# A change to a kernel

A Trainium2 kernel in Tile. Each change is traced through the code before it is run; then its result is given, and at the end why.

## The inputs

From the reference program:

~~~python
D_MODEL = 1024
BATCH = 1
SEQ = 512
DEPTH = 1
D_MIX = D_MODEL
MLSTM_WIDTH = D_MIX // 2
MLSTM_HEADS = 4
MLSTM_HEAD_DIM = MLSTM_WIDTH // MLSTM_HEADS
MLSTM_CHUNK = 64
CONV_WIDTH = 4
POOL_WIDTH = D_MIX - MLSTM_WIDTH
POOL_WINDOWS = (2, 4, 8, 16)
POOL_GROUPS = len(POOL_WINDOWS)
POOL_GROUP_DIM = POOL_WIDTH // POOL_GROUPS
N_IN = 4 * MLSTM_WIDTH + 2 * MLSTM_HEADS + POOL_WIDTH
N_EXPERTS = 32
TOP_K = 4
D_FF = D_MODEL
SWIGLU_LIMIT = 7.0
SWIGLU_ALPHA = 1.702
EXPERT_BLOCK = 128
EPS = 1e-5
kernel_name = "hybrid_mlstm_pool_moe_block"
_drawn_inputs = setup_inputs
def setup_inputs(seed: int = 0) -> dict:
    key = jax.random.key(seed)
    ks = jax.random.split(key, 20)
    f32 = jnp.float32
    L_, D, E, F, H = DEPTH, D_MODEL, N_EXPERTS, D_FF, MLSTM_HEADS
    nrm = lambda k, shape, s: jax.random.normal(k, shape, f32) * s
    x = jax.random.normal(ks[0], (BATCH, SEQ, D), f32)
    norm1_g = 1.0 + nrm(ks[1], (L_, D), 0.02)
    w_in = nrm(ks[2], (L_, D, N_IN), D ** -0.5)
    ig_b = nrm(ks[3], (L_, H), 0.1)
    fg_b = jnp.broadcast_to(jnp.linspace(3.0, 6.0, H, dtype=f32), (L_, H)) + nrm(ks[4], (L_, H), 0.1)
    conv_w = nrm(ks[5], (L_, CONV_WIDTH, 2 * MLSTM_WIDTH), CONV_WIDTH ** -0.5)
    head_norm_g = 1.0 + nrm(ks[6], (L_, MLSTM_WIDTH), 0.02)
    pool_w = nrm(ks[7], (L_, POOL_GROUPS, POOL_GROUP_DIM, POOL_GROUP_DIM), POOL_GROUP_DIM ** -0.5)
    pool_scale = 1.0 + nrm(ks[8], (L_, POOL_WIDTH), 0.02)
    w_out = nrm(ks[9], (L_, D_MIX, D), D_MIX ** -0.5)
    norm2_g = 1.0 + nrm(ks[10], (L_, D), 0.02)
    w_router = nrm(ks[11], (L_, D, E), D ** -0.5)
    b_router = nrm(ks[12], (L_, E), 0.01)
    w_gate = nrm(ks[13], (L_, E, D, F), D ** -0.5)
    b_gate = nrm(ks[14], (L_, E, F), 0.01)
    w_up = nrm(ks[15], (L_, E, D, F), D ** -0.5)
    b_up = nrm(ks[16], (L_, E, F), 0.01)
    w_down = nrm(ks[17], (L_, E, F, D), F ** -0.5)
    b_down = nrm(ks[18], (L_, E, D), 0.01)
    normf_g = 1.0 + nrm(ks[19], (D,), 0.02)
    return {"x": x, "norm1_g": norm1_g, "w_in": w_in, "ig_b": ig_b, "fg_b": fg_b,
            "conv_w": conv_w, "head_norm_g": head_norm_g, "pool_w": pool_w,
            "pool_scale": pool_scale, "w_out": w_out, "norm2_g": norm2_g,
            "w_router": w_router, "b_router": b_router, "w_gate": w_gate,
            "b_gate": b_gate, "w_up": w_up, "b_up": b_up, "w_down": w_down,
            "b_down": b_down, "normf_g": normf_g}
def setup_inputs(seed=0):
    import zlib
    import numpy as np
    out = dict(_drawn_inputs(seed))
    spreads = {}
    factors = {'ig_b': 64.0,
     'head_norm_g': 2.67,
     'b_router': 2.748,
     'b_gate': 25.351,
     'b_up': 26.509,
     'b_down': 24.212,
     'normf_g': 22.781,
     'pool_scale': 2.836}
    for name, (base, spread) in spreads.items():
        noise = np.random.default_rng([zlib.crc32(name.encode()), seed]).standard_normal(out[name].shape)
        drawn = base * np.exp(spread * noise) if base else spread * noise
        out[name] = __import__('jax').numpy.asarray(drawn.astype(out[name].dtype))
    for name, factor in factors.items():
        out[name] = (out[name] * factor).astype(out[name].dtype)
    return out
~~~

## The kernel

This version passes the check below.

~~~python
from contextlib import ExitStack
import concourse.bass as bass
import concourse.tile as tile
from concourse import mybir
from concourse.masks import make_identity
from concourse._compat import with_exitstack
F32 = mybir.dt.float32
FR = mybir.dt.float32r
BF = mybir.dt.bfloat16
I32 = mybir.dt.int32
U32 = mybir.dt.uint32
AF = mybir.ActivationFunctionType
OP = mybir.AluOpType
AX = mybir.AxisListType
PSUM = bass.MemoryType.PSUM
DRAM = bass.MemoryType.DRAM
S, D = 512, 1024
NT = S // 128
NK = D // 128
H, DH = 4, 128
NE = 32
WINDOWS = (2, 4, 8, 16)
EPS = 1e-5
LIMIT = 7.0
ALPHA = 1.702
NB = 4
BIG = 1048576.0
RING = (2, 2, 2)
GU_STEPS = {0: 4, NE: 1}
D_STEPS = {NE: 1}
DBG = {}
MAN = ()
@with_exitstack
def tile_block(ctx, tc, x, norm1_g, w_in, ig_b, fg_b, conv_w, head_norm_g, pool_w, pool_scale,
               w_out, norm2_g, w_router, b_router, w_gate, b_gate, w_up, b_up, w_down, b_down,
               normf_g, out):
    nc = tc.nc
    pe, act, dve, gp, sp = nc.tensor, nc.scalar, nc.vector, nc.gpsimd, nc.sync
    def dump(name, ap):
        if name in DBG:
            sp.dma_start(DBG[name], ap)
    const = ctx.enter_context(tc.tile_pool(name="const", bufs=1))
    dram = ctx.enter_context(tc.tile_pool(name="dram", bufs=1, space=DRAM))
    h2d = dram.tile([S * 4, 256], F32, name="h2d")
    yd = dram.tile([S * 4, 256], F32, name="yd")
    md = dram.tile([H, S], F32, name="md")
    ident = const.tile([128, 128], F32, name="ident")
    make_identity(nc, ident)
    ones_bf = const.tile([128, 128], BF, name="ones_bf")
    gp.memset(ones_bf, 1.0)
    upper = const.tile([128, 128], BF, name="upper")
    gp.affine_select(upper, ones_bf, pattern=[[1, 128]], compare_op=OP.is_gt, fill=0.0, base=0,
                     channel_multiplier=-1)
    iota_i = const.tile([128, 128], I32, name="iota_i")
    iota_e = const.tile([128, NE], F32, name="iota_e")
    gp.iota(iota_i[:, :NE], pattern=[[1, NE]], base=0, channel_multiplier=0)
    gp.tensor_copy(iota_e, iota_i[:, :NE])
    iota_i2 = const.tile([128, 128], I32, name="iota_i2")
    iota_s = const.tile([128, 128], F32, name="iota_s")
    gp.iota(iota_i2, pattern=[[0, 4], [1, 32]], base=0, channel_multiplier=0)
    gp.tensor_copy(iota_s, iota_i2)
    iota_i3 = const.tile([128, 128], I32, name="iota_i3")
    iota_eb = const.tile([128, 128], F32, name="iota_eb")
    gp.iota(iota_i3, pattern=[[16, 32], [1, 4]], base=0, channel_multiplier=0)
    gp.tensor_copy(iota_eb, iota_i3)
    pidx = const.tile([128, 2], I32, name="pidx")
    pcol = const.tile([128, 2], F32, name="pcol")
    gp.iota(pidx[:, 0:1], pattern=[[0, 1]], base=4, channel_multiplier=4)
    gp.iota(pidx[:, 1:2], pattern=[[0, 1]], base=0, channel_multiplier=1)
    jm4_i = const.tile([128, 1], I32, name="jm4_i")
    dve.tensor_scalar(jm4_i, pidx[:, 1:2], 5, None, op0=OP.arith_shift_right)
    gp.tensor_copy(pcol[:, 0:1], pidx[:, 0:1])
    jm4 = const.tile([128, 1], F32, name="jm4")
    dve.tensor_scalar(jm4, jm4_i, -4.0, None, op0=OP.add)
    p4 = pcol[:, 0:1]
    gates_k = const.tile([128, NT, 4], F32, name="gates_k")
    v8 = const.tile([128, NT, 8], F32, name="v8")
    masks = const.tile([128, NT, NE], BF, name="masks")
    ebk = const.tile([128, NT, 4], F32, name="ebk")
    ohs = const.tile([128, NT, 4, 128], BF, name="ohs")
    gi = const.tile([128, NE * NB], I32, name="gi")
    gs = const.tile([128, NE * NB], F32, name="gs")
    cnt = const.tile([1, NE + 1], I32, name="cnt")
    nhalf = const.tile([128, 4], F32, name="nhalf")
    gp.memset(nhalf, -0.5)
    def rstd_of(pool, src, junk):
        ssq = pool.tile([128, 1], F32, name="ssq", tag="ssq", bufs=4)
        act.activation(junk, src, AF.Square, accum_out=ssq)
        r = pool.tile([128, 1], F32, name="rs", tag="rs", bufs=4)
        gp.tensor_scalar(r, ssq, 1.0 / D, EPS, op0=OP.mult, op1=OP.add)
        gp.tensor_tensor(r, r, nhalf[:, 0:1], op=OP.pow)
        return r
    wsrc = [w[0].rearrange("e (p c) f -> e p c f", c=8) for w in (w_gate, w_up, w_down)]
    chunks = []
    for e in range(NE + 1):
        if e < NE:
            chunks += [("gu", e, i) for i in range(4)]
        if e > 0:
            chunks += [("d", e - 1, i) for i in range(2)]
    slots, W, state = [], {}, [0]
    def load_chunks(n):
        for _ in range(n):
            i = state[0]
            if i == len(chunks):
                return
            state[0] += 1
            kind, e, j = key = chunks[i]
            pool, tag = slots[i % len(slots)]
            w = W[key] = pool.tile([128, 4, D], F32, name=tag, tag=tag, bufs=1)
            if kind == "gu":
                for half in range(2):
                    sp.dma_start(w[:, 2 * half:2 * half + 2], wsrc[half][e, :, 2 * j:2 * j + 2, :])
            else:
                for half in range(2):
                    c = 4 * j + 2 * half
                    sp.dma_start(w[:, 2 * half:2 * half + 2], wsrc[2][e, :, c:c + 2, :])
    def open_pool(name, side):
        return ctx.enter_context(tc.tile_pool(name=name, bufs=1, side=side))
    def open_ring(n, side=None):
        pool = open_pool(f"ring{len(slots)}", side)
        slots.extend((pool, f"wr{len(slots) + i}") for i in range(n))
    g = dict(locals())
    open_ring(RING[0], "right")
    mixer(tc, nc, ctx, g)
    slots.extend((g["yp"], tag) for tag in ("yhi", "ylo"))
    open_ring(RING[2])
    load_chunks(2 + RING[2])
    moe(tc, nc, ctx, g)
    overflow(tc, nc, ctx, g)
    combine(tc, nc, ctx, g)
def mixer(tc, nc, ctx, g):
    pe, act, dve, gp, sp = nc.tensor, nc.scalar, nc.vector, nc.gpsimd, nc.sync
    const, ident, dump, rstd_of, x, md = (g[k] for k in ("const", "ident", "dump", "rstd_of", "x", "md"))
    w_in, w_out = g["w_in"], g["w_out"]
    with ExitStack() as cx:
        pp = cx.enter_context(tc.tile_pool(name="mxp", bufs=1, space=PSUM))
        wp = cx.enter_context(tc.tile_pool(name="wp", bufs=1))
        ci = ExitStack()
        mx = ci.enter_context(tc.tile_pool(name="mx", bufs=1))
        ip = ci.enter_context(tc.tile_pool(name="ip", bufs=1))
        cv = ExitStack()
        av = cv.enter_context(tc.tile_pool(name="av", bufs=1))
        def bank(tag, bufs):
            return pp.tile([128, 512], F32, name=tag, tag=tag, bufs=bufs)
        hhi = ip.tile([128, NK, S], FR, name="hhi")
        hlo = ip.tile([128, NK, S], FR, name="hlo")
        def piece(src):
            raw = wp.tile([128, D], F32, name="wraw", tag="wraw", bufs=4)
            k = src.shape[1]
            rv = raw.rearrange("p (k n) -> p k n", k=k)
            sp.dma_start(rv, src)
            return rv
        def split(rv):
            k = rv.shape[1]
            hi = wp.tile([128, D], FR, name="whi", tag="whi", bufs=4)
            lo = wp.tile([128, D], FR, name="wlo", tag="wlo", bufs=4)
            h3, l3 = (z.rearrange("p (k n) -> p k n", k=k) for z in (hi, lo))
            act.activation(h3, rv, AF.Copy)
            dve.tensor_tensor(l3, rv, h3.bitcast(F32), op=OP.subtract)
            return h3, l3
        def rows_piece(col, i):
            return piece(w_in[0, i * 256:(i + 1) * 256, col:col + 512].rearrange("(k p) n -> p k n", p=128))
        def cols_piece(col):
            return piece(w_in[0, :, col:col + 128].rearrange("(k p) n -> p k n", p=128))
        vs = av.tile([128, NT, H, 130], F32, name="vs")
        n1 = tc.tile_pool(name="n1", bufs=1)
        np_ = n1.__enter__()
        xt = [np_.tile([128, D], F32, name=f"x{t}") for t in range(NT)]
        ldx = lambda t: sp.dma_start(xt[t], x[0, t * 128:(t + 1) * 128, :])
        ldx(0)
        g1b = np_.tile([128, D], F32, name="g1b")
        act.dma_start(g1b, g["norm1_g"][0].partition_broadcast(128))
        wv = [rows_piece(1024, 0), rows_piece(1024, 1)]
        ldx(1)
        wv += [rows_piece(1024, 2), rows_piece(1024, 3)]
        ldx(2)
        ldx(3)
        g["load_chunks"](RING[0])
        prow = av.tile([128, 128], F32, name="prow")
        gp.memset(prow, 0.0)
        act.dma_start(prow[0:32, :], g["conv_w"][0].rearrange("w (g p) -> (w g) p", p=128))
        act.dma_start(prow[32:36, :], g["pool_scale"].rearrange("l (g p) -> (l g) p", p=128))
        igb = mx.tile([H, 2], F32, name="igb")
        act.dma_start(igb[:, 0:1], g["ig_b"].rearrange("l h -> h l"))
        act.dma_start(igb[:, 1:2], g["fg_b"].rearrange("l h -> h l"))
        wg_raw = av.tile([128, NK, 8], F32, name="wg_raw")
        act.dma_start(wg_raw, w_in[0, :, 2048:2056].rearrange("(k p) n -> p k n", p=128))
        hng = mx.tile([128, 512], F32, name="hng")
        act.dma_start(hng, g["head_norm_g"][0].partition_broadcast(128))
        plw = mx.tile([128, 4, 128], F32, name="plw")
        act.dma_start(plw, g["pool_w"][0].rearrange("g c d -> c g d"))
        gp.memset(vs[:, :, :, 128:130], 1.0)
        wg = av.tile([128, NK, 128], FR, name="wg")
        gp.memset(wg.bitcast(F32), 0.0)
        hm = mx.tile([128, NT, 512], F32, name="hm")
        cT = mx.tile([128, NT, 36], F32, name="cT")
        pcols = mx.tile([128, 36], F32, name="pcols")
        for t in range(NT):
            junk = np_.tile([128, D], F32, name="junk", tag="junk", bufs=1)
            r = rstd_of(np_, xt[t], junk)
            dve.scalar_tensor_tensor(xt[t], xt[t], r, g1b, op0=OP.mult, op1=OP.mult)
            for half in range(2):
                ps = bank("tr", 2)
                for kk in range(4):
                    k = half * 4 + kk
                    pe.transpose(ps[:, kk * 128:(kk + 1) * 128], xt[t][:, k * 128:(k + 1) * 128], ident)
                pv = ps.rearrange("p (k s) -> p k s", k=4)
                ks, sl = slice(half * 4, half * 4 + 4), slice(t * 128, (t + 1) * 128)
                act.activation(hhi[:, ks, sl], pv, AF.Copy)
                dve.tensor_tensor(hlo[:, ks, sl], pv, hhi[:, ks, sl].bitcast(F32), op=OP.subtract)
            if t == 0:
                wvs = [split(w) for w in wv]
        def moving(ws, t, ps):
            sl = slice(t * 128, (t + 1) * 128)
            for k in range(NK):
                hi, lo = ws[k // 2]
                pe.matmul(ps, hhi[:, k, sl], hi[:, k % 2, :], start=(k == 0), stop=False)
                pe.matmul(ps, hhi[:, k, sl], lo[:, k % 2, :], start=False, stop=False)
                pe.matmul(ps, hlo[:, k, sl], hi[:, k % 2, :], start=False, stop=(k == NK - 1))
        def stationary(w, ps):
            hi, lo = w
            for k in range(NK):
                pe.matmul(ps, hi[:, k, :], hhi[:, k, :], start=(k == 0), stop=False)
                pe.matmul(ps, hi[:, k, :], hlo[:, k, :], start=False, stop=False)
                pe.matmul(ps, lo[:, k, :], hhi[:, k, :], start=False, stop=(k == NK - 1))
        for t in range(NT):
            ps = bank("acc", 3)
            moving(wvs, t, ps)
            act.activation(vs[:, t, :, 0:128], ps.rearrange("p (h d) -> p h d", h=H), AF.Copy)
        pps = bank("tr", 2)
        pe.transpose(pps[:, :128], prow, ident)
        dve.tensor_copy(pcols, pps[:, :36])
        n1.__exit__(None, None, None)
        for j in range(2):
            act.activation(wg[:, :, 32 * j:32 * j + 4], wg_raw[:, :, 4 * j:4 * j + 4], AF.Copy)
            dve.tensor_tensor(wg[:, :, 64 + 32 * j:68 + 32 * j], wg_raw[:, :, 4 * j:4 * j + 4],
                              wg[:, :, 32 * j:32 * j + 4].bitcast(F32), op=OP.subtract)
        ps = bank("acc", 3)
        for hpart in (hhi, hlo):
            for k in range(NK):
                pe.matmul(ps, wg[:, k, :], hpart[:, k, :], start=(hpart is hhi and k == 0),
                          stop=(hpart is hlo and k == NK - 1))
        with tc.tile_pool(name="gp", bufs=1) as gpool:
            gt = gpool.tile([H, 7, S], F32, name="gt")
            ig, z, y, u, r, f, m = (gt[:, j, :] for j in range(7))
            act.activation(y, ps[64:68, :], AF.Copy)
            dve.scalar_tensor_tensor(ig, ps[0:4, :], igb[:, 0:1], y, op0=OP.add, op1=OP.add)
            act.activation(u, ps[32:36, :], AF.Copy)
            act.activation(r, ps[96:100, :], AF.Copy)
            dve.scalar_tensor_tensor(z, u, igb[:, 1:2], r, op0=OP.add, op1=OP.add)
            dve.scalar_tensor_tensor(y, z, -1.0, z, op0=OP.mult, op1=OP.max)
            act.activation(y, y, AF.Exp, scale=-1.0)
            gp.tensor_scalar(u, y, 1.0, None, op0=OP.add)
            act.activation(m, u, AF.Ln)
            dve.scalar_tensor_tensor(r, u, -1.0, y, op0=OP.add, op1=OP.subtract)
            act.activation(u, m, AF.Exp, scale=-1.0)
            gp.tensor_tensor(r, r, u, op=OP.mult)
            gp.tensor_tensor(m, m, r, op=OP.subtract)
            dve.scalar_tensor_tensor(z, z, 0.0, m, op0=OP.min, op1=OP.subtract)
            gp.memset(y, 1.0)
            cm = gpool.tile([36, S], F32, name="cm")
            gp.memset(cm, 0.0)
            c = cm[0:H, :]
            dve.tensor_tensor_scan(f, y, z, 0.0, op0=OP.mult, op1=OP.add)
            gp.tensor_tensor(c, ig, f, op=OP.subtract)
            dve.tensor_tensor_scan(m, c, c, 0.0, op0=OP.max, op1=OP.max)
            gp.tensor_tensor(f, f, m, op=OP.add)
            act.activation(cm[32:36, :], f, AF.Exp, scale=-1.0)
            act.dma_start(md, m)
            ps = bank("tr", 2)
            for t in range(NT):
                pe.transpose(ps[:, t * 36:(t + 1) * 36], cm[:, t * 128:(t + 1) * 128], ident[:36, :36])
            dve.tensor_copy(cT.rearrange("p t c -> p (t c)"), ps[:, :NT * 36])
        at_ctx = ExitStack()
        at = at_ctx.enter_context(tc.tile_pool(name="at", bufs=1))
        offs = [0, 512, 896, 1152]
        def conv(ps, half, h):
            cw = lambda tap: pcols[:, tap * 8 + half * 4 + h:tap * 8 + half * 4 + h + 1]
            buf = at.tile([128, 4 + S], F32, name="cbuf", tag="cbuf", bufs=2)
            gp.memset(buf[:, 0:4], 0.0)
            act.activation(buf[:, 4:], ps, AF.Copy)
            a = at.tile([128, S], F32, name="ca", tag="ca", bufs=2)
            dve.tensor_scalar(a, buf[:, 1:1 + S], cw(0), None, op0=OP.mult)
            for tap in range(1, 4):
                dve.scalar_tensor_tensor(a, buf[:, 1 + tap:1 + tap + S], cw(tap), a, op0=OP.mult, op1=OP.add)
            sg = at.tile([128, S], F32, name=f"qk{half}", tag=f"qk{half}", bufs=2)
            act.activation(sg, a, AF.Sigmoid)
            if half == 0:
                dve.tensor_tensor(sg, a, sg, op=OP.mult)
            else:
                dve.scalar_tensor_tensor(sg, a, DH ** -0.5, sg, op0=OP.mult, op1=OP.mult)
            return sg
        def head(h):
            mb = at.tile([128, S], F32, name="mb", tag="mb", bufs=2)
            act.dma_start(mb, md[h].partition_broadcast(128))
            qk = []
            for half in range(2):
                w = split(cols_piece(half * 512 + h * 128))
                ps_ = bank("acc", 3)
                stationary(w, ps_)
                qk.append(conv(ps_, half, h))
            qT, kT = qk
            P = at.tile([128, 1280], F32, name="P", tag="P", bufs=2)
            for j in range(NT):
                n = S - 128 * j
                ps_ = bank("sc", 1)
                pe.matmul(ps_[:, :n], kT[:, j * 128:(j + 1) * 128], qT[:, j * 128:], start=True, stop=True)
                w = at.tile([128, S], F32, name="w", tag="w", bufs=2)
                act.activation(w[:, :n], mb[:, j * 128:], AF.Exp, bias=cT[:, j, h:h + 1], scale=-1.0)
                gp.affine_select(w[:, :128], w[:, :128], pattern=[[1, 128]], compare_op=OP.is_ge,
                                 fill=0.0, base=0, channel_multiplier=-1)
                dve.tensor_tensor(P[:, offs[j]:offs[j] + n], ps_[:, :n], w[:, :n], op=OP.mult)
            st = at.tile([128, NT, 6], F32, name="st", tag="st", bufs=2)
            mv = at.tile([128, NT, 2], F32, name="mv", tag="mv", bufs=2)
            den = at.tile([128, NT], F32, name="den", tag="den", bufs=2)
            pvs = []
            for tp in range(2):
                ps_ = bank("ms", 2)
                pv = ps_[:, :260].rearrange("p (h d) -> p h d", h=2)
                pvs.append(pv)
                for t2 in range(2):
                    t = tp * 2 + t2
                    for j in range(t + 1):
                        c0 = offs[j] + (t - j) * 128
                        pe.matmul(pv[:, t2, :129], P[:, c0:c0 + 128], vs[:, j, h, :129], start=(j == 0), stop=(j == t))
                for t2 in range(2):
                    dve.bn_stats(st[:, tp * 2 + t2, :], pv[:, t2, :128])
                    dve.bn_aggr(mv[:, tp * 2 + t2, :], st[:, tp * 2 + t2, :])
                dve.tensor_copy(den[:, tp * 2:tp * 2 + 2], pv[:, :, 128])
            r = at.tile([128, NT], F32, name="rr", tag="rr", bufs=2)
            sc = at.tile([128, NT], F32, name="sc", tag="sc", bufs=2)
            nb = at.tile([128, NT], F32, name="nb", tag="nb", bufs=2)
            dve.scalar_tensor_tensor(r, den, -1.0, den, op0=OP.mult, op1=OP.max)
            dve.tensor_tensor(r, r, cT[:, :, 32 + h], op=OP.max)
            dve.reciprocal(r, r)
            dve.tensor_tensor(sc, r, r, op=OP.mult)
            dve.tensor_tensor(sc, sc, mv[:, :, 1], op=OP.mult)
            gp.tensor_scalar(sc, sc, EPS, None, op0=OP.add)
            gp.tensor_tensor(sc, sc, g["nhalf"], op=OP.pow)
            dve.tensor_tensor(sc, sc, r, op=OP.mult)
            dve.scalar_tensor_tensor(nb, mv[:, :, 0], -1.0, sc, op0=OP.mult, op1=OP.mult)
            for t in range(NT):
                hs = slice(h * 128, (h + 1) * 128)
                act.activation(hm[:, t, hs], pvs[t // 2][:, t % 2, :128], AF.Identity,
                               bias=nb[:, t:t + 1], scale=sc[:, t:t + 1])
            hs = slice(h * 128, (h + 1) * 128)
            gp.tensor_tensor(hm[:, :, hs], hm[:, :, hs], hng[:, None, hs].to_broadcast([128, NT, 128]), op=OP.mult)
        for h in range(H):
            head(h)
        at_ctx.close()
        cv.close()
        xs = g["xs"] = g["open_pool"]("x1", "right").tile([128, NT, D], F32, name="xs")
        for t in range(NT):
            act.dma_start(xs[:, t, :], x[0, t * 128:(t + 1) * 128, :])
        yp = g["open_pool"]("yp", "right")
        yhi = yp.tile([128, NK, S], FR, name="yhi")
        ylo = yp.tile([128, NK, S], FR, name="ylo")
        wos = [split(rows_piece(1536, i)) for i in range(4)]
        po_ctx = ExitStack()
        po = po_ctx.enter_context(tc.tile_pool(name="po", bufs=1))
        for t in range(NT):
            sl = slice(t * 128, (t + 1) * 128)
            ps = bank("acc", 3)
            moving(wos, t, ps)
            og = po.tile([128, 512], F32, name="og", tag="og", bufs=2)
            act.activation(og, ps, AF.Sigmoid)
            dve.tensor_tensor(og, og, hm[:, t, :], op=OP.mult)
            ps = bank("tr", 2)
            for h in range(H):
                pe.transpose(ps[:, h * 128:(h + 1) * 128], og[:, h * 128:(h + 1) * 128], ident)
            psv = ps.rearrange("p (h s) -> p h s", h=H)
            act.activation(yhi[:, 0:4, sl], psv, AF.Copy)
            dve.tensor_tensor(ylo[:, 0:4, sl], psv, yhi[:, 0:4, sl].bitcast(F32), op=OP.subtract)
        rc = mx.tile([128, 16], F32, name="rc")
        rci = mx.tile([128, 16], I32, name="rci")
        gp.iota(rci, pattern=[[1, 16]], base=1, channel_multiplier=0)
        gp.tensor_copy(rc, rci)
        dve.reciprocal(rc, rc)
        for gi_ in (3, 2, 1, 0):
            wn = WINDOWS[gi_]
            w = split(cols_piece(2056 + gi_ * 128))
            ps = bank("acc", 3)
            stationary(w, ps)
            up = po.tile([128, 16 + S], F32, name="up", tag="up", bufs=2)
            gp.memset(up[:, 0:16], 0.0)
            act.activation(up[:, 16:], ps, AF.Copy)
            s = up
            sh = 1
            while sh < wn:
                nx = po.tile([128, 16 + S], F32, name="pw", tag="pw", bufs=2)
                eng = gp if sh > 1 else dve
                eng.tensor_tensor(nx[:, sh:], s[:, sh:], s[:, :16 + S - sh], op=OP.add)
                gp.memset(nx[:, :sh], 0.0)
                s = nx
                sh *= 2
            pl = po.tile([128, S], F32, name="pl", tag="pl", bufs=2)
            dve.scalar_tensor_tensor(pl, s[:, 16:], 1.0 / wn, up[:, 16:], op0=OP.mult, op1=OP.subtract)
            e = po.tile([128, 16], F32, name="pe_", tag="pe_", bufs=2)
            dve.tensor_tensor(e[:, :wn], s[:, 16:16 + wn], rc[:, :wn], op=OP.mult)
            dve.tensor_tensor(pl[:, :wn], e[:, :wn], up[:, 16:16 + wn], op=OP.subtract)
            ps = bank("sc", 1)
            pe.matmul(ps, plw[:, gi_, :], pl, start=True, stop=True)
            psc = pcols[:, 32 + gi_:33 + gi_]
            act.activation(yhi[:, 4 + gi_, :], ps, AF.Copy, scale=psc)
            dve.scalar_tensor_tensor(ylo[:, 4 + gi_, :], ps, psc, yhi[:, 4 + gi_, :].bitcast(F32),
                                     op0=OP.mult, op1=OP.subtract)
        po_ctx.close()
        ci.close()
        g["open_ring"](RING[1], "right")
        g["load_chunks"](RING[1])
        g["yp"] = yp
        with tc.tile_pool(name="op", bufs=1) as op:
            rp = op
            g2b = rp.tile([128, D], F32, name="g2b")
            act.dma_start(g2b, g["norm2_g"][0].partition_broadcast(128))
            brb = rp.tile([128, NE], F32, name="brb")
            act.dma_start(brb, g["b_router"][0].partition_broadcast(128))
            wr = rp.tile([128, NK, NE], F32, name="wr")
            wrv = g["w_router"][0].rearrange("(j i h c) e -> c i j h e", j=4, h=2, c=4)
            for c in range(4):
                for h in range(2):
                    act.dma_start(wr.rearrange("p (j h) e -> p j h e", h=2)[c * 32:(c + 1) * 32, :, h, :], wrv[c, :, :, h, :])
            xs = g["xs"]
            masks, v8, ebk, ohs = (g[k] for k in ("masks", "v8", "ebk", "ohs"))
            upper, ones_bf, iota_e, iota_s, iota_eb, p4, jm4 = (
                g[k] for k in ("upper", "ones_bf", "iota_e", "iota_s", "iota_eb", "p4", "jm4"))
            lists = bank("ms", 2)
            def route(t):
                n = rp.tile([128, D], F32, name="n2", tag="n2", bufs=2)
                r = rstd_of(rp, xs[:, t, :], n)
                act.activation(n, xs[:, t, :], AF.Copy, scale=r)
                h2 = rp.tile([128, 4, 8, 32], F32, name="h2", tag="h2", bufs=2)
                dve.tensor_tensor(h2.rearrange("p j c i -> p j i c"), n.rearrange("p (j i c) -> p j i c", j=4, c=8),
                                  g2b.rearrange("p (j i c) -> p j i c", j=4, c=8), op=OP.mult)
                act.dma_start(g["h2d"][t * 512:(t + 1) * 512, :].rearrange("(p j) w -> p (j w)", j=4),
                              h2.rearrange("p j c i -> p (j c i)"))
                hT = rp.tile([128, NK, 128], F32, name="hT", tag="hT", bufs=2)
                for half in range(2):
                    ps = bank("tr", 2)
                    for kk in range(4):
                        k = half * 4 + kk
                        pe.transpose(ps[:, kk * 128:(kk + 1) * 128],
                                     h2.rearrange("p j c i -> p (j c i)")[:, k * 128:(k + 1) * 128], ident)
                    act.activation(hT[:, half * 4:half * 4 + 4, :], ps.rearrange("p (k s) -> p k s", k=4), AF.Copy)
                ps = bank("ms", 2)
                for k in range(NK):
                    pe.matmul(ps[:, :NE], hT[:, k, :], wr[:, k, :], start=(k == 0), stop=(k == NK - 1))
                lg = rp.tile([128, NE], F32, name="lg", tag="lg", bufs=2)
                dve.tensor_tensor(lg, ps[:, :NE], brb, op=OP.add)
                i8 = rp.tile([128, 8], U32, name="i8", tag="i8", bufs=2)
                dve.max(v8[:, t, :], lg)
                dve.max_index(i8, v8[:, t, :], lg)
                xf = rp.tile([128, 4], F32, name="xf", tag="xf", bufs=2)
                dve.tensor_copy(xf, i8[:, 0:4])
                oh = rp.tile([128, 4, NE], F32, name="oh", tag="oh", bufs=2)
                dve.tensor_tensor(oh, iota_e[:, None, :].to_broadcast([128, 4, NE]),
                                  xf[:, :, None].to_broadcast([128, 4, NE]), op=OP.is_equal)
                with nc.allow_low_precision("counts of 0 and 1"):
                    dve.tensor_reduce(masks[:, t, :], oh.rearrange("p k e -> p e k"), axis=AX.X, op=OP.add)
                ps2 = bank("ms", 2)
                pe.matmul(ps2[:, :NE], upper, masks[:, t, :], start=True, stop=(t == 0))
                for tb in range(t):
                    pe.matmul(ps2[:, :NE], ones_bf, masks[:, tb, :], start=False, stop=(tb == t - 1))
                dve.tensor_tensor(oh, oh, ps2[:, None, :NE].to_broadcast([128, 4, NE]), op=OP.mult)
                rk = rp.tile([128, 4], F32, name="rk", tag="rk", bufs=2)
                dve.tensor_reduce(rk, oh, axis=AX.X, op=OP.add)
                bi = rp.tile([128, 4], I32, name="bi", tag="bi", bufs=2)
                dve.tensor_copy(bi, rk)
                dve.tensor_scalar(bi, bi, 5, None, op0=OP.arith_shift_right)
                dve.scalar_tensor_tensor(ebk[:, t, :], xf, 16.0, bi, op0=OP.mult, op1=OP.add)
                sf = rp.tile([128, 4], F32, name="sf", tag="sf", bufs=2)
                dve.scalar_tensor_tensor(sf, bi, -32.0, rk, op0=OP.mult, op1=OP.add)
                rh = rp.tile([128, 4, 256], BF, name="rh", tag="rh", bufs=2)
                for k in range(4):
                    dve.tensor_scalar(ohs[:, t, k, :], iota_s, sf[:, k:k + 1], None, op0=OP.is_equal)
                    eb = ebk[:, t, k:k + 1]
                    dve.tensor_scalar(rh[:, k, 0:128], iota_eb, eb, p4, op0=OP.is_equal, op1=OP.mult)
                    dve.tensor_scalar(rh[:, k, 128:256], iota_eb, eb, 512.0 * t, op0=OP.is_equal, op1=OP.mult)
                    pe.matmul(lists[:, :256], ohs[:, t, k, :], rh[:, k, :], start=(t == 0 and k == 0),
                              stop=(t == NT - 1 and k == 3))
            def finish_lists():
                gi, cnt = g["gi"], g["cnt"]
                pc = bank("ms", 2)
                for t in range(NT):
                    pe.matmul(pc[0:1, :NE], ones_bf[:, 0:1], masks[:, t, :], start=(t == 0), stop=(t == NT - 1))
                dve.tensor_copy(cnt[:, :NE], pc[0:1, :NE])
                dve.tensor_reduce(cnt[:, NE:NE + 1], pc[0:1, :NE], axis=AX.X, op=OP.max)
                ga = rp.tile([128, 128], F32, name="ga")
                dve.tensor_scalar(ga, lists[:, :128], 0.0, BIG, op0=OP.is_equal, op1=OP.mult)
                dve.scalar_tensor_tensor(ga, lists[:, :128], jm4, ga, op0=OP.add, op1=OP.add)
                dve.tensor_tensor(gi, ga, lists[:, 128:256], op=OP.add)
            for tp in range(2):
                ps = [[bank("acc", 3), bank("acc", 3)], [bank("acc", 3), bank("sc", 1)]]
                for k in range(NK):
                    i = k
                    whi, wlo = (z[:, 0, :] for z in split(
                        piece(w_out[0, k * 128:(k + 1) * 128, :].rearrange("(k p) n -> p k n", k=1))))
                    for tt in range(2):
                        t = tp * 2 + tt
                        sl = slice(t * 128, (t + 1) * 128)
                        for nh in range(2):
                            cs = slice(nh * 512, (nh + 1) * 512)
                            pe.matmul(ps[tt][nh], yhi[:, k, sl], whi[:, cs], start=(i == 0), stop=False)
                            pe.matmul(ps[tt][nh], yhi[:, k, sl], wlo[:, cs], start=False, stop=False)
                            pe.matmul(ps[tt][nh], ylo[:, k, sl], whi[:, cs], start=False, stop=(i == NK - 1))
                for tt in range(2):
                    t = tp * 2 + tt
                    for nh in range(2):
                        cs = slice(nh * 512, (nh + 1) * 512)
                        dve.tensor_tensor(xs[:, t, cs], xs[:, t, cs], ps[tt][nh], op=OP.add)
                    act.dma_start(g["yd"][t * 512:(t + 1) * 512, :].rearrange("(p j) w -> p (j w)", j=4), xs[:, t, :])
                    route(t)
            dump("x1", xs)
            finish_lists()
def moe(tc, nc, ctx, g):
    pe, act, dve, gp, sp = nc.tensor, nc.scalar, nc.vector, nc.gpsimd, nc.sync
    const, ident = (g[k] for k in ("const", "ident"))
    gi, gs, cnt, h2d, yd, ohs, ebk, gates_k, v8, iota_eb = (
        g[k] for k in ("gi", "gs", "cnt", "h2d", "yd", "ohs", "ebk", "gates_k", "v8", "iota_eb"))
    W, load_chunks = g["W"], g["load_chunks"]
    with tc.tile_pool(name="mo", bufs=1) as mo, tc.tile_pool(name="mop", bufs=1, space=PSUM) as pp:
        bgu_all = mo.tile([128, 512], F32, name="bgu_all")
        bd_all = mo.tile([128, 256], F32, name="bd_all")
        act.dma_start(bgu_all[:, 0:256], g["b_gate"][0].rearrange("e (q n) -> (e q) n", q=4))
        act.dma_start(bgu_all[:, 256:512], g["b_up"][0].rearrange("e (q n) -> (e q) n", q=4))
        act.dma_start(bd_all, g["b_down"][0].rearrange("e (q n) -> (e q) n", q=4))
        xg = [[mo.tile([128, 256], F32, name=f"xg{u}{b}") for b in range(NB)] for u in range(2)]
        for u in range(2):
            for b in range(NB):
                gp.memset(xg[u][b], 0.0)
        gub = [pp.tile([128, 512], F32, name=f"gub{b}") for b in range(NB)]
        db = [pp.tile([128, 512], F32, name=f"db{b}") for b in range(2)]
        db += gub[2:]
        for ps in gub[2:]:
            dve.memset(ps, 0.0)
        XT, AT, BT, CT, GR = {}, {}, {}, {}, {}
        scat = []
        def gather_block(e, b):
            gp.indirect_dma_start(out=xg[e % 2][b], out_offset=None, in_=h2d,
                                  in_offset=bass.IndirectOffsetOnAxis(ap=gi[:, e * NB + b:e * NB + b + 1], axis=0),
                                  bounds_check=S * 4 - 1, oob_is_err=False)
        def gather(e):
            gather_block(e, 0)
            gather_block(e, 1)
            CT[e] = mo.tile([1, 1], I32, name="ce", tag="ce", bufs=4)
            dve.tensor_copy(CT[e], cnt[0:1, e:e + 1])
            GR[e] = gp.value_load(CT[e], min_val=0, max_val=S)
            with tc.If(GR[e] > 64):
                gather_block(e, 2)
                with tc.If(GR[e] > 96):
                    gather_block(e, 3)
        def xpose(e):
            XT[e] = []
            for b in range(NB):
                t = mo.tile([128, 256], F32, name=f"xt{b}", tag=f"xt{b}", bufs=2)
                dve.transpose(t, xg[e % 2][b])
                XT[e].append(t)
        def bias(e):
            ps = pp.tile([128, 512], F32, name="bps", tag="bps", bufs=1)
            ps2 = pp.tile([128, 256], F32, name="bps2", tag="bps2", bufs=1)
            for dst, src in ((ps, bgu_all), (ps2, bd_all)):
                for q in range(4):
                    pe.matmul(dst[q * 32:(q + 1) * 32, :], ident[:, 4 * e + q:4 * e + q + 1].to_broadcast([128, 32]),
                              src, start=True, stop=True)
            bt = mo.tile([128, 512], F32, name="bgt", tag="bgt", bufs=2)
            bd = mo.tile([128, 256], F32, name="bdt", tag="bdt", bufs=2)
            act.activation(bt, ps, AF.Copy)
            act.activation(bd, ps2, AF.Copy)
            BT[e] = (bt, bd)
        def each(e, mm, steps):
            for i in range(steps):
                cs = range(8 * i // steps, 8 * (i + 1) // steps)
                mm(e, (0, 1), cs)
                with tc.If(CR[e] > 64):
                    mm(e, (2,), cs)
                    with tc.If(CR[e] > 96):
                        mm(e, (3,), cs)
        def gu_mm(e, blocks, cs):
            for c in cs:
                w = W["gu", e, c // 2].rearrange("p (g c) f -> p g c f", g=2)
                for b in blocks:
                    for q in range(4):
                        pe.matmul(gub[b][q * 32:(q + 1) * 32, :], XT[e][b][:, c * 32:(c + 1) * 32],
                                  w[:, :, c % 2, q * 256:(q + 1) * 256], start=(c == 0), stop=(c == 7))
        def act_block(e, b):
            bt = BT[e][0]
            t = mo.tile([128, 512], F32, name="t", tag="t", bufs=2)
            dve.tensor_tensor(t, gub[b], bt, op=OP.add)
            sg = mo.tile([128, 256], F32, name="sg", tag="sg", bufs=2)
            at = mo.tile([128, 256], F32, name=f"at{b}", tag=f"at{b}", bufs=2)
            swiglu(act, dve, t, sg, at)
            AT[e, b] = at
        def d_mm(e, blocks, cs):
            for c in cs:
                w = W["d", e, c // 4]
                for b in blocks:
                    for q in range(4):
                        pe.matmul(db[b][q * 32:(q + 1) * 32, :256],
                                  AT[e, b][:, c * 32:(c + 1) * 32], w[:, c % 4, q * 256:(q + 1) * 256],
                                  start=(c == 0), stop=(c == 7))
        def y_block(e, b):
            y = mo.tile([128, 256], F32, name="y", tag="y", bufs=6)
            dve.tensor_tensor(y, db[b][:, :256], BT[e][1], op=OP.add)
            dve.tensor_scalar(y, y, gs[:, e * NB + b:e * NB + b + 1], None, op0=OP.mult)
            return y
        def softmax():
            nv = mo.tile([128, NT], F32, name="nv")
            sm = mo.tile([128, NT], F32, name="sm")
            dve.tensor_scalar(nv, v8[:, :, 0], -1.0, None, op0=OP.mult)
            for t in range(NT):
                act.activation(gates_k[:, t, :], v8[:, t, 0:4], AF.Exp, bias=nv[:, t:t + 1], accum_out=sm[:, t:t + 1])
            dve.reciprocal(sm, sm)
            dve.tensor_tensor(gates_k, gates_k, sm[:, :, None].to_broadcast([128, NT, 4]), op=OP.mult)
            ps = pp.tile([128, 256], F32, name="bps2", tag="bps2", bufs=1)
            for t in range(NT):
                o = mo.tile([128, 4, 128], F32, name="o32", tag="t", bufs=2)
                r = mo.tile([128, 4, 128], F32, name="r32", tag="t", bufs=2)
                dve.tensor_copy(o, ohs[:, t])
                for k in range(4):
                    dve.tensor_scalar(r[:, k, :], iota_eb, ebk[:, t, k:k + 1], gates_k[:, t, k:k + 1],
                                      op0=OP.is_equal, op1=OP.mult)
                    pe.matmul(ps[:, :128], o[:, k, :], r[:, k, :], start=(t == 0 and k == 0),
                              stop=(t == NT - 1 and k == 3))
            dve.tensor_copy(gs, ps[:, :128])
        def scatter_block(e, b, y):
            i = gp.indirect_dma_start(out=yd, out_offset=bass.IndirectOffsetOnAxis(
                ap=gi[:, e * NB + b:e * NB + b + 1], axis=0), in_=y, in_offset=None,
                bounds_check=S * 4 - 1, oob_is_err=False, compute_op=OP.add)
            for o in scat[4 * e:]:
                tc.declare_no_dep(i.ins, o.ins, reason="an expert's tokens differ")
            scat.append(i)
        CR = {}
        if MAN:
            ctx.enter_context(tc.manual_schedule(engines={getattr(mybir.EngineType, n) for n in MAN}))
        gather(0)
        xpose(0)
        for e in range(NE + 1):
            if e < NE:
                bias(e)
                CR[e] = pe.value_load(CT[e], min_val=0, max_val=S)
                if e + 1 < NE:
                    gather(e + 1)
                each(e, gu_mm, GU_STEPS.get(e, GU_STEPS[NE]))
                load_chunks(4)
                if e == 0:
                    softmax()
                if e + 1 < NE:
                    xpose(e + 1)
                for b in (2, 3, 0, 1):
                    act_block(e, b)
            if e > 0:
                d = e - 1
                each(d, d_mm, D_STEPS.get(d, D_STEPS[NE]))
                load_chunks(2)
                ys = [y_block(d, b) for b in range(NB)]
                scatter_block(d, 0, ys[0])
                scatter_block(d, 1, ys[1])
                with tc.If(GR[d] > 64):
                    scatter_block(d, 2, ys[2])
                    with tc.If(GR[d] > 96):
                        scatter_block(d, 3, ys[3])
def overflow(tc, nc, ctx, g):
    pe, act, dve, gp, sp = nc.tensor, nc.scalar, nc.vector, nc.gpsimd, nc.sync
    cnt, h2d, yd, ohs, ebk, p4, jm4, gates_k = (
        g[k] for k in ("cnt", "h2d", "yd", "ohs", "ebk", "p4", "jm4", "gates_k"))
    wg, wu, wd = (g[k][0].rearrange("e (p c) f -> p e c f", c=8) for k in ("w_gate", "w_up", "w_down"))
    most = nc.values_load(cnt[0:1, NE:NE + 1], min_val=0, max_val=S)
    with tc.If(most > 32 * NB):
        with tc.tile_pool(name="ov", bufs=1) as ov, tc.tile_pool(name="ovp", bufs=1, space=PSUM) as pp:
            nblk = ov.tile([1, NE], I32, name="nblk")
            dve.tensor_scalar(nblk, cnt[:, :NE], 31.0, None, op0=OP.add)
            dve.tensor_scalar(nblk, nblk, 5, None, op0=OP.arith_shift_right)
            ids_i = ov.tile([128, NE * 16], I32, name="ids_i")
            ids = ov.tile([128, NE * 16], F32, name="ids")
            gp.iota(ids_i, pattern=[[1, NE * 16]], base=0, channel_multiplier=0)
            gp.tensor_copy(ids, ids_i)
            vals = ov.tile([128, NT, 4, 2], F32, name="vals")
            for t in range(NT):
                for k in range(4):
                    gp.memset(vals[:, t, k, 1:2], 512.0 * t)
                    gp.tensor_copy(vals[:, t, k, 0:1], p4)
            with tc.For_i(0, NE, 1) as e:
                n_e = nc.values_load(nblk[0:1, bass.ds(e, 1)], min_val=0, max_val=16)
                with tc.For_i(NB, n_e, 1) as b:
                    eq = ov.tile([128, NT * 4], F32, name="eq")
                    dve.tensor_scalar(eq, ebk.rearrange("p t k -> p (t k)"), ids[:, bass.ds(e * 16 + b, 1)], None,
                                      op0=OP.is_equal)
                    rh = ov.tile([128, NT * 4, 2], BF, name="rh")
                    dve.tensor_tensor(rh, vals.rearrange("p t k v -> p (t k) v"),
                                      eq[:, :, None].to_broadcast([128, NT * 4, 2]), op=OP.mult)
                    pl = pp.tile([128, 2], F32, name="pl")
                    for i in range(NT * 4):
                        pe.matmul(pl, ohs[:, i // 4, i % 4, :], rh[:, i, :], start=(i == 0), stop=(i == NT * 4 - 1))
                    ga = ov.tile([128, 1], F32, name="ga")
                    gx = ov.tile([128, 1], I32, name="gx")
                    gr = ov.tile([128, NT * 4], F32, name="gr")
                    dve.tensor_tensor(gr, eq, gates_k.rearrange("p t k -> p (t k)"), op=OP.mult)
                    pg = pp.tile([128, 1], F32, name="pg")
                    for i in range(NT * 4):
                        o32 = ov.tile([128, 128], F32, name="o32", tag="o32", bufs=2)
                        dve.tensor_copy(o32, ohs[:, i // 4, i % 4, :])
                        pe.matmul(pg, o32, gr[:, i:i + 1], start=(i == 0), stop=(i == NT * 4 - 1))
                    gc = ov.tile([128, 1], F32, name="gc")
                    dve.tensor_copy(gc, pg)
                    dve.tensor_scalar(ga, pl[:, 0:1], 0.0, BIG, op0=OP.is_equal, op1=OP.mult)
                    dve.scalar_tensor_tensor(ga, pl[:, 0:1], jm4, ga, op0=OP.add, op1=OP.add)
                    dve.tensor_tensor(gx, ga, pl[:, 1:2], op=OP.add)
                    xg = ov.tile([128, 256], F32, name="xg")
                    gp.memset(xg, 0.0)
                    gp.indirect_dma_start(out=xg, out_offset=None, in_=h2d,
                                          in_offset=bass.IndirectOffsetOnAxis(ap=gx, axis=0),
                                          bounds_check=S * 4 - 1, oob_is_err=False)
                    xt = ov.tile([128, 256], F32, name="xt")
                    dve.transpose(xt, xg)
                    bias = ov.tile([128, 3, 256], F32, name="bias")
                    for j, src in enumerate((g["b_gate"], g["b_up"], g["b_down"])):
                        for q in range(4):
                            act.dma_start(bias[q * 32:(q + 1) * 32, j, :],
                                          src[0, bass.ds(e, 1), q * 256:(q + 1) * 256].to_broadcast([32, 256]))
                    ps = pp.tile([128, 512], F32, name="ps")
                    for c in range(8):
                        w = ov.tile([128, 2, D], F32, name="w", tag="w", bufs=3)
                        for j, src in enumerate((wg, wu)):
                            sp.dma_start(w[:, j, :], src[:, bass.ds(e, 1), c, :].rearrange("p e f -> p (e f)"))
                        for q in range(4):
                            pe.matmul(ps[q * 32:(q + 1) * 32, :], xt[:, c * 32:(c + 1) * 32],
                                      w[:, :, q * 256:(q + 1) * 256], start=(c == 0), stop=(c == 7))
                    t = ov.tile([128, 512], F32, name="t")
                    sg = ov.tile([128, 256], F32, name="sg")
                    at = ov.tile([128, 256], F32, name="at")
                    dve.tensor_tensor(t, ps, bias[:, 0:2, :].rearrange("p j n -> p (j n)"), op=OP.add)
                    swiglu(act, dve, t, sg, at)
                    p2 = pp.tile([128, 256], F32, name="p2")
                    for c in range(8):
                        w = ov.tile([128, 2, D], F32, name="w", tag="w", bufs=3)
                        sp.dma_start(w[:, 0, :], wd[:, bass.ds(e, 1), c, :].rearrange("p e f -> p (e f)"))
                        for q in range(4):
                            pe.matmul(p2[q * 32:(q + 1) * 32, :], at[:, c * 32:(c + 1) * 32],
                                      w[:, 0, q * 256:(q + 1) * 256], start=(c == 0), stop=(c == 7))
                    y = ov.tile([128, 256], F32, name="y")
                    dve.tensor_tensor(y, p2, bias[:, 2, :], op=OP.add)
                    dve.tensor_scalar(y, y, gc, None, op0=OP.mult)
                    gp.indirect_dma_start(out=yd, out_offset=bass.IndirectOffsetOnAxis(ap=gx, axis=0), in_=y,
                                          in_offset=None, bounds_check=S * 4 - 1, oob_is_err=False, compute_op=OP.add)
def swiglu(act, dve, t, sg, at):
    dve.tensor_scalar(t[:, 0:256], t[:, 0:256], LIMIT, None, op0=OP.min)
    act.activation(sg, t[:, 0:256], AF.Sigmoid, scale=ALPHA)
    dve.tensor_scalar(t[:, 256:], t[:, 256:], LIMIT, -LIMIT, op0=OP.min, op1=OP.max)
    dve.tensor_tensor(sg, sg, t[:, 0:256], op=OP.mult)
    dve.scalar_tensor_tensor(sg, t[:, 256:], 1.0, sg, op0=OP.add, op1=OP.mult)
    dve.transpose(at.rearrange("p (c s) -> p c s", c=8), sg.rearrange("p (i c) -> p c i", c=8))
def combine(tc, nc, ctx, g):
    act, dve, sp, yd, out = nc.scalar, nc.vector, nc.sync, g["yd"], g["out"]
    with tc.tile_pool(name="cb", bufs=1) as cb:
        nfb = cb.tile([128, D], F32, name="nfb")
        act.dma_start(nfb, g["normf_g"].partition_broadcast(128))
        for t in range(NT):
            a = cb.tile([128, D], F32, name="a", tag="a", bufs=4)
            sp.dma_start(a, yd[t * 512:(t + 1) * 512, :].rearrange("(p j) w -> p (j w)", j=4))
            o = cb.tile([128, D], F32, name="o", tag="o", bufs=2)
            r = g["rstd_of"](cb, a, o)
            dve.scalar_tensor_tensor(o, a, r, nfb, op0=OP.mult, op1=OP.mult)
            act.dma_start(out[0, t * 128:(t + 1) * 128, :], o)
_INS = ["x", "norm1_g", "w_in", "ig_b", "fg_b", "conv_w", "head_norm_g", "pool_w", "pool_scale", "w_out",
        "norm2_g", "w_router", "b_router", "w_gate", "b_gate", "w_up", "b_up", "w_down", "b_down", "normf_g"]
_OUTS = [((1, 512, 1024), "float32")]
def kernel(**inputs):
    import numpy as _np
    import concourse.bacc as _bacc
    import concourse.tile as _tile
    from concourse import mybir as _mybir
    from concourse.bass_utils import run_bass_kernel_spmd as _run
    nc = _bacc.Bacc("TRN2", target_bir_lowering=False, num_devices=1)
    arrays, args = {}, []
    for name in _INS:
        a = _np.ascontiguousarray(inputs[name])
        arrays[f"in_{name}_dram"] = a
        args.append(nc.dram_tensor(f"in_{name}_dram", a.shape, _mybir.dt.from_np(a.dtype), kind="ExternalInput").ap())
    for i, (shape, dtype) in enumerate(_OUTS):
        dt = _mybir.dt.from_np(_np.dtype(dtype))
        args.append(nc.dram_tensor(f"out_{i}_dram", shape, dt, kind="ExternalOutput").ap())
    with _tile.TileContext(nc) as tc:
        tile_block(tc, *args)
    r = _run(nc, [arrays], core_ids=[0])
    got = tuple(r.results[0][f"out_{i}_dram"] for i in range(len(_OUTS)))
    return got[0]
~~~

## The check

Each version is built for the chip and then run in the instruction-level simulator with its race detector on. The run must end, and the outputs must be finite and agree with the reference within bounds. A version can fail by a data race, a semaphore race, a deadlock, NaN or inf, wrong values, a read of memory that it has not written, or a refusal by the build. The simulator fills memory that was never written with NaN and refuses most reads of bytes that still belong to an earlier tile. Tile gives a tile its slot at its first write; tiles of one tag take their slots in the order in which the code first writes them, while other ready work may be reordered; a deadlock over slots is found when the kernel is built.

## Change 1, to the kernel above

~~~diff
--- before.py
+++ after.py
@@ -29,7 +29,7 @@
 GU_STEPS = {0: 4, NE: 1}
 D_STEPS = {NE: 1}
 DBG = {}
-MAN = ()
+MAN=("PE","Activation","DVE","Pool","SP")
 @with_exitstack
 def tile_block(ctx, tc, x, norm1_g, w_in, ig_b, fg_b, conv_w, head_norm_g, pool_w, pool_scale,
                w_out, norm2_g, w_router, b_router, w_gate, b_gate, w_up, b_up, w_down, b_down,
@@ -582,14 +582,18 @@
                     for q in range(4):
                         pe.matmul(gub[b][q * 32:(q + 1) * 32, :], XT[e][b][:, c * 32:(c + 1) * 32],
                                   w[:, :, c % 2, q * 256:(q + 1) * 256], start=(c == 0), stop=(c == 7))
-        def act_block(e, b):
-            bt = BT[e][0]
-            t = mo.tile([128, 512], F32, name="t", tag="t", bufs=2)
-            dve.tensor_tensor(t, gub[b], bt, op=OP.add)
-            sg = mo.tile([128, 256], F32, name="sg", tag="sg", bufs=2)
-            at = mo.tile([128, 256], F32, name=f"at{b}", tag=f"at{b}", bufs=2)
-            swiglu(act, dve, t, sg, at)
-            AT[e, b] = at
+        def act_blocks(e):
+            bt, order, ts, sgs = BT[e][0], (2, 3, 0, 1), {}, {}
+            for b in order:
+                t = ts[b] = mo.tile([128, 512], F32, name="t", tag="t", bufs=4)
+                dve.tensor_tensor(t, gub[b], bt, op=OP.add)
+                dve.tensor_scalar(t[:, 0:256], t[:, 0:256], LIMIT, None, op0=OP.min)
+                sg = sgs[b] = mo.tile([128, 256], F32, name="sg", tag="sg", bufs=4)
+                act.activation(sg, t[:, 0:256], AF.Sigmoid, scale=ALPHA)
+            for b in order:
+                swiglu(dve, ts[b], sgs[b])
+                AT[e, b] = mo.tile([128, 256], F32, name=f"at{b}", tag=f"at{b}", bufs=2)
+                dve.transpose(AT[e, b].rearrange("p (c s) -> p c s", c=8), sgs[b].rearrange("p (i c) -> p c i", c=8))
         def d_mm(e, blocks, cs):
             for c in cs:
                 w = W["d", e, c // 4]
@@ -640,14 +644,12 @@
                 CR[e] = pe.value_load(CT[e], min_val=0, max_val=S)
                 if e + 1 < NE:
                     gather(e + 1)
+                    xpose(e + 1)
                 each(e, gu_mm, GU_STEPS.get(e, GU_STEPS[NE]))
                 load_chunks(4)
                 if e == 0:
                     softmax()
-                if e + 1 < NE:
-                    xpose(e + 1)
-                for b in (2, 3, 0, 1):
-                    act_block(e, b)
+                act_blocks(e)
             if e > 0:
                 d = e - 1
                 each(d, d_mm, D_STEPS.get(d, D_STEPS[NE]))
@@ -729,7 +731,10 @@
                     sg = ov.tile([128, 256], F32, name="sg")
                     at = ov.tile([128, 256], F32, name="at")
                     dve.tensor_tensor(t, ps, bias[:, 0:2, :].rearrange("p j n -> p (j n)"), op=OP.add)
-                    swiglu(act, dve, t, sg, at)
+                    dve.tensor_scalar(t[:, 0:256], t[:, 0:256], LIMIT, None, op0=OP.min)
+                    act.activation(sg, t[:, 0:256], AF.Sigmoid, scale=ALPHA)
+                    swiglu(dve, t, sg)
+                    dve.transpose(at.rearrange("p (c s) -> p c s", c=8), sg.rearrange("p (i c) -> p c i", c=8))
                     p2 = pp.tile([128, 256], F32, name="p2")
                     for c in range(8):
                         w = ov.tile([128, 2, D], F32, name="w", tag="w", bufs=3)
@@ -742,13 +747,10 @@
                     dve.tensor_scalar(y, y, gc, None, op0=OP.mult)
                     gp.indirect_dma_start(out=yd, out_offset=bass.IndirectOffsetOnAxis(ap=gx, axis=0), in_=y,
                                           in_offset=None, bounds_check=S * 4 - 1, oob_is_err=False, compute_op=OP.add)
-def swiglu(act, dve, t, sg, at):
-    dve.tensor_scalar(t[:, 0:256], t[:, 0:256], LIMIT, None, op0=OP.min)
-    act.activation(sg, t[:, 0:256], AF.Sigmoid, scale=ALPHA)
+def swiglu(dve, t, sg):
     dve.tensor_scalar(t[:, 256:], t[:, 256:], LIMIT, -LIMIT, op0=OP.min, op1=OP.max)
     dve.tensor_tensor(sg, sg, t[:, 0:256], op=OP.mult)
     dve.scalar_tensor_tensor(sg, t[:, 256:], 1.0, sg, op0=OP.add, op1=OP.mult)
-    dve.transpose(at.rearrange("p (c s) -> p c s", c=8), sg.rearrange("p (i c) -> p c i", c=8))
 def combine(tc, nc, ctx, g):
     act, dve, sp, yd, out = nc.scalar, nc.vector, nc.sync, g["yd"], g["out"]
     with tc.tile_pool(name="cb", bufs=1) as cb:
~~~

### Trace

1. Hunks in order.
   - `MAN=("PE","Activation","DVE","Pool","SP")` makes `if MAN:` in `moe` true. `tc.manual_schedule` is entered on `ctx`, so it stays on through `overflow` and `combine`.
   - `act_block` becomes `act_blocks`. Tags `t` and `sg` get bufs=4, `at{b}` keeps 2. All sigmoids come before the gate products. The banks read are `gub[0..3]`.
   - `xpose(e + 1)` moves before `each(e, gu_mm, ...)`, touching `xg[(e+1)%2]` and tags `xt0..xt3`.
   - `overflow` inlines the min, sigmoid and transpose around `swiglu(dve, t, sg)`.
   - `swiglu` loses `act`, `at`, its first two operations and its transpose.

2. Names and arguments. `act_blocks(e)` calls `swiglu(dve, ts[b], sgs[b])` and `overflow` calls `swiglu(dve, t, sg)`. Both match the new signature. `act_block` has no remaining caller. `getattr(mybir.EngineType, n)` is built from five engine names; printed text shows no contradiction to them, and the unprinted enum is not guessed at.

3. Arithmetic of one block. Old order: min on `t[:, 0:256]`, sigmoid to `sg`, clamp of `t[:, 256:]`, product, add-one product, transpose. New order in the first loop: add, min, sigmoid. In the second: clamp, product, `scalar_tensor_tensor`, transpose. The operands are the same. `sg` is written by the activation before `dve.tensor_tensor(sg, sg, t[:, 0:256])` reads it, and the clamp touches the other half of `t`. `AT[e, b]` is fully written by the transpose: 8x32 columns of 256. The values do not change.

4. Are new operands legal? All moved instructions use SBUF tiles on DVE or ACT. The add reads `gub[b]` from PSUM and `bt` from SBUF, so one PSUM input, as the Trainium skill's PSUM page permits for VectorE. The transposes stay in 32x32 blocks, SBUF to SBUF. Each engine switch, `sg` from ACT to DVE, is a tile dependency that Tile turns into a wait.

5. Slots of `t` in `act_blocks`. Order (2,3,0,1) first-writes four tiles before the second loop reads any for the last time. With four slots the first loop fits. At e=1 the first `t` waits for e=0's block 2, whose last reader is `scalar_tensor_tensor(sg, t[:, 256:], ...)`, already earlier on DVE. `sg` is alike: its last reader is the transpose of e=0, and the writer on ACT waits for DVE work that is already ahead. This closes at four slots.

6. Does softmax disturb that tag? It still writes `o32` and `r32` with `tag="t", bufs=2`, while `act_blocks` says `bufs=4`. If the tag held only two slots, block 0's add would wait for block 2's release, which sits behind it on DVE: a cycle. If the builder refused unequal counts, the build would stop. If it takes the larger count, all is well. The printed code does not show the rule. Each tile states its own request, and nothing printed makes the first request a cap. It remains the main uncertainty. Softmax's own writes are safe at two or four: `o` of t=2 waits for the four matmuls of t=0 at worst, already queued on PE.

7. Space while `mo` is open, in bytes per partition. `mo`: `bgu_all` 2048, `bd_all` 1024, `xg` 8192, `xt` 8192, `bgt` 4096, `bdt` 2048, `t` 8192, `sg` 4096, `at` 8192, `y` 6144, and about 192 for `ce`, `nv`, `sm`: 52416. Outside: six ring slots 98304, `yhi` and `ylo` 32768, `xs` 16384. `const`: `ident` 512, `ones_bf` and `upper` 512, `iota_i`, `iota_i2`, `iota_s`, `iota_i3`, `iota_eb` 2560, `iota_e` 128, `pidx`, `pcol`, `jm4_i`, `jm4` 128, `gates_k`, `v8`, `masks`, `ebk` 512, `ohs` 4096, `gi` and `gs` 1024, `cnt` and `nhalf` 192: 9664. The sum is 209536. The Trainium skill's SBUF page gives 224 KiB less 16 KiB, about 212992, so 3456 remain. It fits. PSUM: `gub` 4, `db` 2, `bps` 1, `bps2` 1, eight banks, unchanged.

8. Moved transpose, e=0. `gather(1)` writes `xg[1]`, then `xpose(1)` reads it into the second `xt` slots while `XT[0]` is still to be read by `gu_mm(0)`. Two slots suffice. At e=1, `xpose(2)` needs the slot of `XT[0]`, whose last reader `gu_mm(0)` is earlier on PE. `gather(2)` rewrites `xg[0]`, last read by `xpose(0)`, earlier on DVE. At e=30, `xpose(31)` follows `gather(31)`; at e=31 both are skipped. Is `XT[e]` ever missing? `xpose(0)` precedes the loop. Blocks 2 and 3 not gathered hold the memset zeros or an older expert's finite rows.

9. Program order on each engine for a middle trip, e=5, d=4.
   - PE: bias 5, `CR[5]`, gu 5, d 4.
   - Pool: `GR[6]` and gathers 6, scatters 4.
   - DVE: `CT[6]` copy, transposes 6, activations 5, `y` of 4.
   - ACT: bias copies 5, sigmoids 5.
   - SP: four chunks, then two.

   Could DVE's transposes 6 hold up what they wait for? They need gathers 6, which need `CT[6]`, earlier on DVE, and on Pool scatters 3, which need `y` of 3 from trip 4, earlier on DVE. PE's gu 5 needs `XT[5]` from trip 4. Its bias banks need ACT's copies of trip 4, behind nothing that waits on trip 5. d 4 needs `AT[4]` from trip 4, and blocks 2 and 3 need `gub[2]`, `gub[3]` read by activations 5, which need gu 5 and ACT's bias copies 5. No wait runs backwards.

10. `y` has six slots. Trip 6's third tile waits for trip 5's first scatter; that scatter follows `gather(6)` on Pool and its own `y`. `gather(7)` precedes scatters 5 only in the next trip's order and needs `CT[7]`, written before `y` of trip 6's turn. It closes.

11. SP ring, eight slots. Eight chunks are loaded before `moe`: gu0 and gu1. After gu 0, chunks 8 to 11 take slots 0 to 3. After gu 1, chunks 12 to 15 take slots 4 to 7. After d 0, whose weights are chunks 8 and 9, chunks 16 and 17 take slots 0 and 1. At e=2 gu reads chunks 10 to 13, and 18 to 21 follow them. At e=32 `load_chunks(2)` finds the list exhausted and returns. Each DMA waits on PE work already before it, so in-order SP cannot stall.

12. Softmax at e=0 under program order. PE: gu 0, softmax matmuls, then bias 1. `bps2` has one slot; softmax's tile waits for ACT's copy of bias 0, and bias 1 waits for `dve.tensor_copy(gs, ...)`, before `act_blocks(0)` on DVE. The exps stand before the sigmoids on ACT. `gs` is first read by `y_block(0, b)` in trip 1, after its write.

13. PSUM sharing. The `gub` adds and later PE writes stay under Tile's bank tracking. `db[2]` is `gub[2]`: activations read it, then d writes, then `y` reads, then gu of the next trip writes, in both DVE and PE order. Scatter independence is declared only within `scat[4 * e:]`; the change leaves it alone, so experts stay ordered.

14. `overflow` and `combine`. In the loop body ACT issues bias DMAs, then the sigmoid; SP loads sixteen `w` tiles over three slots, each released by the matmuls of its trip; `at` is written before the second matmuls. In `combine`, `o` has two slots, and its third writer waits for an output DMA issued earlier on ACT. Program order suffices.

15. Weighing. No race, wrong value or cycle follows from the printed lines. The riskiest new access is the four-deep `t` against softmax's `bufs=2`: with two slots it would be a build deadlock, with a strict builder a refusal, and the request `tag="t", bufs=4` closes it otherwise. Next comes the space margin of 3456 bytes. The forecast is that the version passes.

Verdict before the run: it passes the check (chance of passing: 77 in 100).

### Result

The version was refused by the build.

~~~text
AssertionError: In a pool, same tags must have the same bufs, align_bytes and offset, but bufs 4 != 2 or align_bytes 32 != 32 or offset None != None for t
  line 785, in kernel: tile_block(tc, *args)
  line 128, in tile_block: moe(tc, nc, ctx, g)
  line 652, in moe: act_blocks(e)
  line 588, in act_blocks: t = ts[b] = mo.tile([128, 512], F32, name="t", tag="t", bufs=4)
~~~

## Trying a fix

Step 6 found this fault. The message's bufs 4 is the new tile `t` in `act_blocks`; 2 is what softmax's `o32` and `r32` still request under tag `t` of pool `mo`. Both must say 4, since lowering the new count would restore step 6's cycle.

~~~diff
--- before.py
+++ after.py
@@ -618,6 +618,6 @@
             ps = pp.tile([128, 256], F32, name="bps2", tag="bps2", bufs=1)
             for t in range(NT):
-                o = mo.tile([128, 4, 128], F32, name="o32", tag="t", bufs=2)
-                r = mo.tile([128, 4, 128], F32, name="r32", tag="t", bufs=2)
+                o = mo.tile([128, 4, 128], F32, name="o32", tag="t", bufs=4)
+                r = mo.tile([128, 4, 128], F32, name="r32", tag="t", bufs=4)
                 dve.tensor_copy(o, ohs[:, t])
                 for k in range(4):
~~~

All three requests for tag `t` in `mo` now say 4, and `sg` has a single request there. Each slot stays 2048 bytes, so the total of 209536 in step 7 already counts the four. Softmax's third pair of tiles waits for the first pair's matmuls, which precede it. The remaining risk is a fault that the refusal hid: a stall under the full manual schedule or the thin space margin. Passing is more likely. Chance of passing: 84 in 100.

The patched version passed the check.

The run confirms that equal counts end the refusal and that the kernel passes with `MAN` naming five engines; the patched version was not run on a chip. The patch cures the fault, adds no ordering and gives up no part of the change. "Both must say 4" is too strong: three requests of 5 would also agree, and the 2048 more bytes fit step 7's margin of 3456. No other printed tag needs mending.

## Why change 1 failed

The message states the deciding rule: requests for one tag in one pool have to agree in `bufs`, `align_bytes` and `offset`; here only `bufs` differed. The check compares them at the `tile()` call, while the kernel is traced, so neither scheduling nor slot release plays a part. Before the change `act_block` and `softmax()` asked for the same number, which kept these lines legal.

On a chip. The build refuses this version, so no program exists and nothing reaches a chip.

The trace in hindsight. Step 6 went wrong in its weighing. It found the exact pair and named a refusal as one outcome, then closed with "nothing printed makes the first request a cap" and leaned on the larger count. No printed line supports merging unequal counts. What the printed code did show is that tags requested in several places repeat one count within their pool: softmax's `t` and `act_block`'s `t` both say 2, `bps2` says 1 in both places, and `w` in `overflow` says 3 twice. The diff broke that agreement in one place only. Step 15 named a strict builder's refusal again, gave it too little weight again, and so made the false forecast "that the version passes".

Step 6 also said that softmax's `o` of t=2 waits at worst for the matmuls of t=0, at two or four slots. That holds for four slots; with two it would wait for those of t=1.

Step 7 counted four slots for `t`, and the patched version builds with those four. Steps 9 to 12 argued about program order under `MAN`, which the refused build never reached. The patched version keeps all five engines in `MAN` and passes, which agrees with their conclusion that no wait runs backwards.

To carry over. When a change alters `bufs` on a tagged tile, search the same pool for every other `tile()` call with that tag, helpers that borrow it included, and compare the counts; unequal ones are refused. The same holds for `align_bytes` and `offset`.
